# A change to a kernel

A Trainium2 kernel in raw Bass. Each change is traced through the code before it is run; then its result is given, and at the end why.

## The inputs

From the reference program:

~~~python
D_MODEL = 1024
BATCH = 1
SEQ = 256
DEPTH = 2
HEAD_DIM = 64
ATT_WIDTH = D_MODEL // 2
ATT_HEADS = ATT_WIDTH // HEAD_DIM
SG_WIDTH = D_MODEL // 4
SG_GROUPS = 4
SG_GROUP_DIM = SG_WIDTH // SG_GROUPS
CONV_WIDTH = D_MODEL // 4
MIX_WIDTH = ATT_WIDTH + SG_WIDTH + CONV_WIDTH
Q_OFF = 0
K_OFF = Q_OFF + ATT_WIDTH
V_OFF = K_OFF + ATT_WIDTH
SGU_OFF = V_OFF + ATT_WIDTH
SGV_OFF = SGU_OFF + SG_WIDTH
CA_OFF = SGV_OFF + SG_WIDTH
CG_OFF = CA_OFF + CONV_WIDTH
IN_COLS = CG_OFF + CONV_WIDTH
MOBA_BLOCK = 256
MOBA_TOPK = 3
Q_CHUNK = 128
SG_CHUNK = 128
CONV_TAPS = 31
ROPE_THETA = 10000.0
N_EXPERTS = 16
N_EXPERT_GROUPS = 4
EXPERTS_PER_GROUP = N_EXPERTS // N_EXPERT_GROUPS
TOP_K = 2
D_EXPERT = D_MODEL // 2
LN_EPS = 1e-5
NEG = -1e30
DEEPNORM_ALPHA = (2.0 * DEPTH) ** 0.25
DEEPNORM_BETA = (8.0 * DEPTH) ** -0.25
kernel_name = "hymba_moba_gmlp_conformer_grouped_moe"
_drawn_inputs = setup_inputs
def setup_inputs(seed: int = 0) -> dict:
    key = jax.random.key(seed)
    ks = jax.random.split(key, 24)
    f32 = jnp.float32
    nrm = lambda k, shape, sc: jax.random.normal(k, shape, f32) * sc
    gain = lambda k, shape: 1.0 + 0.02 * jax.random.normal(k, shape, f32)
    return {
        "x": jax.random.normal(ks[0], (BATCH, SEQ, D_MODEL), f32),
        "ln_in_g": gain(ks[1], (D_MODEL,)),
        "ln_in_b": nrm(ks[2], (D_MODEL,), 0.02),
        "w_in": nrm(ks[3], (DEPTH, D_MODEL, IN_COLS), D_MODEL ** -0.5),
        "w_out": nrm(ks[4], (DEPTH, MIX_WIDTH, D_MODEL), MIX_WIDTH ** -0.5 * DEEPNORM_BETA),
        "sg_ln_g": gain(ks[5], (DEPTH, SG_WIDTH)),
        "sg_ln_b": nrm(ks[6], (DEPTH, SG_WIDTH), 0.02),
        "sg_w": nrm(ks[7], (DEPTH, SG_GROUPS, SG_CHUNK, SG_CHUNK), SG_CHUNK ** -0.5),
        "sg_b": gain(ks[8], (DEPTH, SG_GROUPS, SG_CHUNK)),
        "conv_w": nrm(ks[9], (DEPTH, CONV_TAPS, CONV_WIDTH), CONV_TAPS ** -0.5),
        "conv_b": nrm(ks[10], (DEPTH, CONV_WIDTH), 0.02),
        "conv_ln_g": gain(ks[11], (DEPTH, CONV_WIDTH)),
        "conv_ln_b": nrm(ks[12], (DEPTH, CONV_WIDTH), 0.02),
        "ln_mix_g": gain(ks[13], (DEPTH, D_MODEL)),
        "ln_mix_b": nrm(ks[14], (DEPTH, D_MODEL), 0.02),
        "w_router": nrm(ks[15], (D_MODEL, N_EXPERTS), D_MODEL ** -0.5),
        "router_bias": nrm(ks[16], (N_EXPERTS,), 0.01),
        "w_gate": nrm(ks[17], (DEPTH, N_EXPERTS, D_MODEL, D_EXPERT), D_MODEL ** -0.5),
        "w_up": nrm(ks[18], (DEPTH, N_EXPERTS, D_MODEL, D_EXPERT), D_MODEL ** -0.5),
        "w_down": nrm(ks[19], (DEPTH, N_EXPERTS, D_EXPERT, D_MODEL), D_EXPERT ** -0.5 * DEEPNORM_BETA),
        "ln_ffn_g": gain(ks[20], (DEPTH, D_MODEL)),
        "ln_ffn_b": nrm(ks[21], (DEPTH, D_MODEL), 0.02),
    }
def setup_inputs(seed=0):
    import zlib
    import numpy as np
    out = dict(_drawn_inputs(seed))
    spreads = {}
    factors = {'sg_ln_g': 14.596,
     'sg_ln_b': 17.202,
     'sg_b': 4.627,
     'conv_b': 3.012,
     'conv_ln_g': 4.413,
     'conv_ln_b': 8.0}
    for name, (base, spread) in spreads.items():
        noise = np.random.default_rng([zlib.crc32(name.encode()), seed]).standard_normal(out[name].shape)
        drawn = base * np.exp(spread * noise) if base else spread * noise
        out[name] = __import__('jax').numpy.asarray(drawn.astype(out[name].dtype))
    for name, factor in factors.items():
        out[name] = (out[name] * factor).astype(out[name].dtype)
    return out
~~~

## The kernel

This version passes the check below. Parts that the changes do not touch are left out, as marked.

~~~python
import math
from contextlib import ExitStack
import numpy as np
import concourse.bass as bass
from concourse import mybir
ALU = mybir.AluOpType
ACT = mybir.ActivationFunctionType
AX_X = mybir.AxisListType.X
F32 = mybir.dt.float32
BF16 = mybir.dt.bfloat16
I32 = mybir.dt.int32
F32R = mybir.dt.float32r
P = 128
SEQ = 256
TB = SEQ // P
D = 1024
KC = D // P
DEPTH = 2
HD = 64
HEADS = 8
ATT = HEADS * HD
SG = 256
GROUPS = 4
CV = 256
CB = CV // P
TAPS = 31
PAD = TAPS - 1
EXPERTS = 16
EGROUPS = 4
PER_GROUP = EXPERTS // EGROUPS
DE = 512
FC = DE // P
PAIRS = EXPERTS // 2
SLOTS = 64
ROUNDS = SEQ // SLOTS
EPS = 1e-5
NEG = -1e30
ALPHA = (2.0 * DEPTH) ** 0.25
SCALE = HD ** -0.5
BANK = 512
UNIT = 4096
RING = 8
SLABS = 5 + 2
PAIR_UNITS = 6
LAYER_UNITS = SLABS + PAIR_UNITS * PAIRS
SLAB_COLS = [2048, 0, 512, 1536, 1024]
BODY = 4
TURNS = BODY * PAIR_UNITS // RING
ITERS = PAIRS // BODY
assert BODY * PAIR_UNITS % RING == 0
KEEP_START, KEEP_NORM, KEEP_MIX, KEEP_ROUTER, KEEP_SLOTS = 18, 17, 4, 12, 8
TR_ACT, TR_DVE = TB + 3, TB + 1
T_COS, T_SIN, T_IOTA, T_TIE, T_ID, T_BEFORE, T_MASK = 0, 64, 128, 192, 208, 336, 464
T_COLS = T_MASK + 256
OUT_CHUNKS = [4, 5, 6, 7, 0, 1, 2, 3]
SPLITS = 4
LN_TILES = 4 * TB
COL_NORMS = 2 * DEPTH
def constants():
    t = np.zeros((P, T_COLS), np.float32)
    half = HD // 2
    inv = (10000.0 ** (-np.arange(half, dtype=np.float64) / half)).astype(np.float32)
    ang = np.arange(SEQ, dtype=np.float32)[:, None] * inv[None, :]
    for b in range(TB):
        t[:, T_COS + b * half:T_COS + (b + 1) * half] = np.cos(ang[b * P:(b + 1) * P].astype(np.float64))
        t[:, T_SIN + b * half:T_SIN + (b + 1) * half] = np.sin(ang[b * P:(b + 1) * P].astype(np.float64))
    t[:, T_IOTA:T_IOTA + SLOTS] = 1 + np.arange(SLOTS)
    t[:, T_TIE:T_TIE + 16] = (np.arange(4)[None, :] < np.arange(4)[:, None]).reshape(-1)
    r = np.arange(P)
    t[:, T_ID:T_ID + P] = r[:, None] == r[None, :]
    t[:, T_BEFORE:T_BEFORE + P] = r[:, None] < r[None, :]
    t[:, T_MASK + P:T_MASK + 2 * P] = np.where(r[None, :] > r[:, None], np.float32(NEG), np.float32(0))
    return t
def trunk(nc, x, ln_in_g, ln_in_b, w_in, w_out, sg_ln_g, sg_ln_b, sg_w, sg_b, conv_w, conv_b,
          conv_ln_g, conv_ln_b, ln_mix_g, ln_mix_b, w_router, router_bias, w_gate, w_up, w_down,
          ln_ffn_g, ln_ffn_b, table, out):
    with ExitStack() as ctx:
        def sb(name, shape, dt=F32):
            return ctx.enter_context(nc.sbuf_tensor(name, [P] + shape, dt))
        def sem(name):
            return ctx.enter_context(nc.semaphore(name))
        bank = [ctx.enter_context(nc.psum_tensor(f"bank{i}", [P, BANK], F32)) for i in range(8)]
        ring = sb("ring", [RING, UNIT])
        h = sb("h", [TB, D])
        xT = sb("xT", [KC, SEQ])
        xT_at = nc.sbuf_base - 4 * KC * SEQ
        mix = sb("mix", [TB, D])
        normal = mix
        acc = mix
        area_a = sb("area_a", [3072])
        area_a_at = nc.sbuf_base - 4 * 3072
        area_b = sb("area_b", [3072])
        area_b_at = nc.sbuf_base - 4 * 3072
        uv = sb("uv", [TB, 2 * SG])
        v_rows = mix[:, :, 0:ATT]
        glu = sb("glu", [CB, PAD + SEQ])
        conv = mix[:, 0, 0:CB * SEQ].rearrange("p (c t) -> p c t", c=CB)
        ln_par = sb("ln_par", [2, D])
        col_par = sb("col_par", [COL_NORMS, 2, KC])
        sg_ln = sb("sg_ln", [DEPTH, 2, SG])
        cv_ln = sb("cv_ln", [DEPTH, 2, CV])
        sgwT = sb("sgwT", [DEPTH, GROUPS, P])
        sgbT = sb("sgbT", [DEPTH * GROUPS])
        tapsT = sb("tapsT", [CB, DEPTH * TAPS + DEPTH])
        w_rt = sb("w_rt", [KC, EXPERTS])
        r_bias = sb("r_bias", [EXPERTS])
        tab = sb("tab", [T_BEFORE])
        before_bf = sb("before_bf", [P], BF16)
# ... lines 109 to 140 left out
        back = [area_b[:, 1024 + 256 * i:1280 + 256 * i].rearrange("p (b t) -> p b t", b=TB) for i in range(2)]
        pick = area_b[:, 1536:1792].rearrange("p (b s) -> p b s", b=TB)
        pick_w = area_b[:, 1792:2048].rearrange("p (b s) -> p b s", b=TB)
        sgw_rows = area_a[:, 0:1024].rearrange("p (n s) -> p n s", n=DEPTH * GROUPS)
        taps_rows = area_a[0:DEPTH * TAPS + DEPTH, 1024:1280]
        sgb_rows = area_a[0:DEPTH * GROUPS, 1280:1408]
        orders = area_b[:, 0:3 * P]
# ... lines 148 to 152 left out
        w_split = [nc.alloc_sbuf_tensor_at(f"w_split{i}", [P, 2, BANK], F32R,
                                           offset=area_a_at + i * 4096 if i < 3 else area_b_at + 8192)
                   for i in range(SPLITS)]
        ident = tab[:, T_ID:T_ID + P]
# ... lines 157 to 219 left out
        class Pass:
            def __init__(self, name, used_sem, landed_sems, unit0, used0, pair0, rounds):
                self.unit0 = unit0
                self.load0 = unit0 if rounds == 1 and name == "main" else 0
                self.used0 = used0
                self.pair0 = pair0
                self.rounds = rounds
                self.used = used_sem
                self.landed = landed_sems
        def moe_sems(name):
            return {k: sem(f"{name}_{k}") for k in (
                "pick", "gathered", "pick_t", "xe", "back", "silu", "hid", "hid_t", "hidT", "down_half", "y", "comb", "added", "renumber")}
        main_sems = moe_sems("moe")
        passes = []
# ... lines 234 to 241 left out
        def unit_at(n):
            return ring[:, n % RING, :]
        def wait_unit(pe, n):
            pe.wait_ge(landed[n % RING], 16 * (n // RING + 1))
        def bcast_row(ap1d, n):
            return ap1d.rearrange("(a n) -> a n", a=1).to_broadcast([P, n])
        block = ctx.enter_context(nc.Block())
        @block.sync
        def _(sp):
# ... lines 251 to 258 left out
            def load_setup():
                sp.dma_start(ln_par[:, 0, :], bcast_row(ln_in_g, D)).then_inc(par_in, 16)
                sp.dma_start(ln_par[:, 1, :], bcast_row(ln_in_b, D)).then_inc(par_in, 16)
                sp.dma_start(taps_rows[0:DEPTH * TAPS, :], conv_w.rearrange("l k c -> (l k) c")).then_inc(setup_in, 16)
                sp.dma_start(taps_rows[DEPTH * TAPS:, :], conv_b).then_inc(setup_in, 16)
                sp.dma_start(sgb_rows, sg_b.rearrange("l g t -> (l g) t")).then_inc(setup_in, 16)
                sp.dma_start(sgw_rows, sg_w.rearrange("l g t s -> t (l g) s")).then_inc(setup_in, 16)
            def load_small():
                sp.dma_start(orders, table[:, T_BEFORE:T_COLS]).then_inc(small_in, 16)
                sp.dma_start(w_rt[:, :, :], w_router.rearrange("(p c) n -> p c n", c=KC)).then_inc(small_in, 16)
                sp.dma_start(r_bias[:, :], bcast_row(router_bias, EXPERTS)).then_inc(small_in, 16)
                for dst, g, s in ((sg_ln, sg_ln_g, sg_ln_b), (cv_ln, conv_ln_g, conv_ln_b)):
                    for i, src in enumerate((g, s)):
                        sp.dma_start(dst[:, :, i, :],
                                     src.rearrange("(a l) n -> a l n", a=1).to_broadcast([P, DEPTH, SG]))\
                          .then_inc(small_in, 16)
            def load_slab(l, i, n):
# ... lines 276 to 278 left out
                if i < 5:
                    src = w_in[l].rearrange("(p c) n -> p c n", c=KC)[:, :, SLAB_COLS[i]:SLAB_COLS[i] + BANK]
                else:
                    src = w_out[l].rearrange("(c p) n -> p c n", p=P)[:, :, (i - 5) * BANK:(i - 4) * BANK]
                if n == 0:
                    sp.dma_start(dst[:, :, CV:], src[:, :, CV:]).then_inc(first_half_in, 16)
                    sp.dma_start(dst[:, :, 0:CV], src[:, :, 0:CV]).then_inc(landed[0], 16)
                else:
                    sp.dma_start(dst, src).then_inc(landed[n % RING], 16)
            def load_pairs(l, ps, rnd, it):
                for j in range(BODY):
                    first = it * (2 * BODY) + 2 * j
                    for u in range(PAIR_UNITS):
                        k = PAIR_UNITS * j + u
                        turn = rnd * (ITERS * BODY * PAIR_UNITS) + it * (BODY * PAIR_UNITS)
                        sp.wait_ge(ps.used, turn + (ps.used0 + k - RING + 1))
                        half = u // 2 if u < 4 else u - 4
                        if u < 4:
                            w = (w_gate, w_up)[u % 2][l].rearrange("e (p c) n -> p e (c n)", c=KC)
                        else:
                            w = w_down[l].rearrange("e (p c) n -> p e (c n)", c=FC)
                        src = w[:, bass.ds(first, 2), half * 2048:(half + 1) * 2048]
# ... lines 301 to 303 left out
            for l in range(DEPTH):
                main, more = passes[l]
                for i in range(SLABS):
                    load_slab(l, i, l * LAYER_UNITS + i)
                    if l == 0 and i == 0:
                        load_setup()
                    if l == 0 and i == 1:
                        load_small()
                with sp.Fori(0, ITERS) as it:
# ... lines 313 to 327 left out
        def _(pe):
# ... lines 329 to 333 left out
                    pe.transpose(bank[3][:, cb * nt:(cb + 1) * nt], taps_rows[:, cb * P:(cb + 1) * P],
                                 ident[0:nt, 0:nt])
                pe.transpose(bank[3][:, 256:256 + DEPTH * GROUPS], sgb_rows,
                             ident[0:DEPTH * GROUPS, 0:DEPTH * GROUPS]).then_inc(setup_pe, 1)
                for n in range(DEPTH * GROUPS):
                    mm = pe.transpose(bank[6 + n // 4][:, (n % 4) * P:(n % 4 + 1) * P], sgw_rows[:, n, :], ident)
                    if n % 4 == 3:
                        mm.then_inc(setup_pe, 1)
            def keep_clock(at, n):
                for _ in range(n):
                    pe.matmul(bank[at][:, :], ones_bf[:, :], ones_bf[:, :].unsqueeze(1).to_broadcast([P, 4, P]),
                              start=True, stop=True)
            def turn(src, b):
                for half in range(2):
                    dst = bank[2 * b + half]
                    for c in range(4):
                        mm = pe.transpose(dst[:, c * P:(c + 1) * P], src[:, b, 4 * half + c::KC], ident)
                    mm.then_inc(tr_pe, 1)
            def wait_xT(l, stage, b):
                pe.wait_ge(tr_act, TR_ACT * l + (b + 1 if stage == 0 else TB + 2 + b))
                pe.wait_ge(tr_dve, TR_DVE * l + (b + 1 if stage == 0 else TB + b))
            def block_slab(n, b, dst):
                wait_unit(pe, n)
                w = unit_at(n).rearrange("p (c n) -> p c n", c=KC)
                for c in range(KC):
                    mm = pe.matmul(dst[:, :], xT[:, c, b * P:(b + 1) * P], w[:, c, :],
                                   start=c == 0, stop=c == KC - 1)
                if b == TB - 1:
                    mm.then_inc(used, 1)
                return mm
            def product(l, i, b):
                n, k0 = i // KC, i % KC
                if k0 % 4 == 0:
                    pe.wait_ge(x_lo_ready, 2 * TB * l + TB * (k0 // 4) + b + 1)
                pe.wait_ge(w_lo_ready, 2 * KC * l + i + 1)
                w = w_split[i % SPLITS]
                for k, (x, part) in enumerate(((x_hi, 0), (x_hi, 1), (x_lo, 0))):
                    mm = pe.matmul(bank[4 + 2 * b + n][:, :], x[:, k0, b * P:(b + 1) * P], w[:, part, :],
                                   start=k0 == 0 and k == 0, stop=k0 == KC - 1 and k == 2)
                    if k0 == KC - 1 and b == 0 and k == 0:
                        mm.then_inc(used, 1)
                if b == TB - 1:
                    mm.then_inc(chunk_used, 1)
                return mm
            def rows_slab(n, banks):
                for b in range(TB):
                    block_slab(n, b, bank[banks[b]])
            def experts(l, ps, rnd, it):
                s = ps.s
                pairs_before = rnd * PAIRS + it * BODY
                def nth(name, j, k=1, per=1):
                    pe.wait_ge(s[name], pairs_before * per + ((ps.pair0 + j) * per + k))
                def landed_unit(k):
                    at = (ps.unit0 + k) % RING
                    turns = rnd * (ITERS * TURNS * 16) + it * (TURNS * 16)
                    pe.wait_ge(ps.landed[at], turns + 16 * ((ps.load0 + k) // RING + 1))
                    return ring[:, at, :]
                def gather(j):
                    nth("pick", j, 1, 2)
                    for c in range(KC):
                        for b in range(TB):
                            mm = pe.matmul(bank[c // 4][:, (c % 4) * P:(c % 4 + 1) * P], h[:, b, c::KC],
                                           pick[:, b, :], start=b == 0, stop=b == TB - 1)
                        if c % 4 == 3:
                            mm.then_inc(s["gathered"], 1)
                    nth("pick", j, 2, 2)
                    if j >= 2:
                        nth("added", j - 2, 3, 4)
                    elif j == 1:
                        nth("back", 0)
                    for b in range(TB):
                        mm = pe.transpose(bank[7][:, b * P:(b + 1) * P], pick_w[:, b, :], ident)
                    mm.then_inc(s["pick_t"], 1)
                def gate_up(j):
                    for u in range(4):
                        if u % 2 == 0:
                            nth("xe", j, u // 2 + 1, 2)
                        w = landed_unit(PAIR_UNITS * j + u).rearrange("p (e c n) -> p e c n", e=2, c=4)
                        for c in range(4):
                            for e in range(2):
                                k = 4 * (u // 2) + c
                                mm = pe.matmul(bank[2 + u % 2][e * SLOTS:(e + 1) * SLOTS, :],
                                               xe[:, k, e * SLOTS:(e + 1) * SLOTS], w[:, e, c, :],
                                               start=k == 0, stop=k == KC - 1)
                        mm.then_inc(ps.used, 1)
                def turn_hid(j):
                    nth("hid", j)
                    for c in range(FC):
                        mm = pe.transpose(bank[2][:, c * P:(c + 1) * P], hid[:, c::FC], ident)
                    mm.then_inc(s["hid_t"], 1)
                def down(j):
                    nth("hidT", j)
                    for u in range(2):
                        w = landed_unit(PAIR_UNITS * j + 4 + u).rearrange("p (e c n) -> p e c n", e=2, c=2)
                        for n in range(2):
                            for c in range(2):
                                for e in range(2):
                                    k = 2 * u + c
                                    mm = pe.matmul(bank[5 + n][e * SLOTS:(e + 1) * SLOTS, :],
                                                   hidT[:, k, e * SLOTS:(e + 1) * SLOTS],
                                                   w[:, e, c, n * BANK:(n + 1) * BANK],
                                                   start=k == 0, stop=k == FC - 1)
                            if u == 1 and n == 0:
                                mm.then_inc(s["down_half"], 1)
                        mm.then_inc(ps.used, 1)
                def combine(j):
                    nth("back", min(j + 1, BODY - 1))
                    for k in range(4):
                        n, b = k // 2, k % 2
                        if b == 0:
                            nth("y", j, n + 1, 2)
                        if k == 1 and j:
                            nth("added", j - 1, 4, 4)
                        if k >= 2:
                            nth("added", j, k - 1, 4)
                        mm = pe.matmul(bank[(7, 4)[k % 2]][:, :], back[j % 2][:, b, :],
                                       y[:, n * BANK:(n + 1) * BANK], start=True, stop=True)
                        mm.then_inc(s["comb"], 1)
                gather(0)
                for j in range(BODY):
                    gate_up(j)
                    if j:
                        combine(j - 1)
                    elif j < BODY - 1:
                        gather(j + 1)
                    turn_hid(j)
                    if j and j < BODY - 1:
                        gather(j + 1)
                    down(j)
                combine(BODY - 1)
                nth("added", BODY - 1, 4, 4)
            pe.wait_ge(pool_const, 3)
            keep_clock(5, KEEP_START)
            pe.wait_ge(table_in, 16)
            for l in range(DEPTH):
                u0 = l * LAYER_UNITS
                if l:
                    keep_clock(5, KEEP_NORM)
                for b in range(TB):
                    pe.wait_ge(norm_ready, 2 * TB * l + b + 1)
                    turn(normal, b)
                wait_xT(l, 0, TB - 1)
                w = unit_at(u0).rearrange("p (c n) -> p c n", c=KC)
                for k in (2, 3, 0, 1):
                    if l == 0 and k == 2:
                        pe.wait_ge(first_half_in, 16)
                    elif k == (2, 0)[l == 0]:
                        wait_unit(pe, u0)
                    for c in range(KC):
                        mm = pe.matmul(bank[4 + k // 2][:, (k % 2) * SEQ:(k % 2 + 1) * SEQ],
                                       w[:, c, k * P:(k + 1) * P], xT[:, c, :], start=c == 0, stop=c == KC - 1)
                mm.then_inc(used, 1)
                if l == 0:
                    setup()
                rows_slab(u0 + 1, (0, 1))
                if l == 0:
                    pe.wait_ge(setup_copied, 1)
                rows_slab(u0 + 2, (2, 3))
                pe.wait_ge(conv_step, CB * TAPS * (l + 1))
                for b in range(TB):
                    for cb in range(CB):
                        mm = pe.transpose(bank[4][:, b * CV + cb * P:b * CV + (cb + 1) * P],
                                          conv[:, cb, b * P:(b + 1) * P], ident)
                mm.then_inc(convT_pe, 1)
                rows_slab(u0 + 3, (6, 7))
                pe.wait_ge(rot_done, 2 * TB * (l + 1))
                for b in range(TB):
                    for i in range(2):
                        for hp in range(HEADS // 2):
                            mm = pe.transpose(bank[2 * i + b][:, hp * P:(hp + 1) * P],
                                              qk_rows[:, b, i * ATT + hp * P:i * ATT + (hp + 1) * P], ident)
                        mm.then_inc(qkT_pe, 1)
                pe.wait_ge(conv_ln_done, TB * (l + 1))
                block_slab(u0 + 4, 0, bank[4]).then_inc(v0_pe, 1)
                pe.wait_ge(gelu_ready, TB * (l + 1))
                pe.wait_ge(qkT_act, 2 * l + 1)
                pe.wait_ge(qkT_dve, 2 * l + 1)
                for par in range(2):
                    pe.matmul(bank[6 + par][:, :], ident_bf[:, :],
                              mask_bf[:, P:2 * P].unsqueeze(1).to_broadcast([P, 4, P]), start=True, stop=False,
                              skip_group_check=True)
                for hp in range(HEADS // 2):
                    for par in range(2):
                        q = slice(par * HD, (par + 1) * HD)
                        mm = pe.matmul(bank[6 + par][:, hp * P:(hp + 1) * P], qkT[q, 0, hp, 0:P], qkT[q, 1, hp, 0:P],
# ... lines 519 to 543 left out
                for g in range(6):
                    pe.wait_ge(prob_ready, 3 * l + g // 2 + 1)
                    for i in range(4):
                        src = prob0[:, 4 * g + i, :] if g < 2 else prob1[:, 2 * g - 4 + i // 2, (i % 2) * P:(i % 2 + 1) * P]
                        mm = pe.transpose(bank[(g + 6) % 8][:, i * P:(i + 1) * P], src, ident)
                    mm.then_inc(probT_pe, 1)
# ... lines 550 to 583 left out
                for b in range(TB):
                    pe.wait_ge(norm_ready, 2 * TB * l + TB + b + 1)
                    turn(normal, b)
                    if b == 0:
                        keep_clock(5, KEEP_MIX)
                if l == 0:
                    pe.wait_ge(small_in, 16 * 7)
# ... lines 591 to 595 left out
                mm.then_inc(router_pe, 1)
                keep_clock(7, KEEP_ROUTER)
                pe.wait_ge(mask_ready, l + 1)
                pe.wait_ge(casts, 3)
# ... lines 600 to 603 left out
                pe.matmul(bank[5][:, 32:48], ones_bf[:, :], mask_row[:, 1, :], start=False, stop=True)\
                  .then_inc(before_pe, 1)
                keep_clock(7, KEEP_SLOTS)
                main, more = passes[l]
                pe.wait_ge(h_ready, 2 * TB * (l + 1))
# ... lines 609 to 617 left out
        def _(act):
            def next_params(gain, shift, free_after):
                act.wait_ge(h_ready, free_after)
                act.dma_start(ln_par[:, 0, :], bcast_row(gain, D)).then_inc(par_in, 16)
                act.dma_start(ln_par[:, 1, :], bcast_row(shift, D)).then_inc(par_in, 16)
            def scaled_columns(stage, norm, parts):
                for b, half in parts:
                    act.wait_ge(tr_pe, 4 * stage + 2 * b + half + 1)
                    for i in range(4):
                        c = 4 * half + i
                        ins = act.activation(xT[:, c, b * P:(b + 1) * P], bank[2 * b + half][:, i * P:(i + 1) * P],
                                             ACT.Identity, scale=col_par[:, norm, 0, c:c + 1],
                                             bias=col_par[:, norm, 1, c:c + 1])
                    ins.then_inc(tr_act, 1)
            def w_high(l, i):
                n = l * LAYER_UNITS + 5 + i // KC
                if i % KC == 0:
                    act.wait_ge(landed[n % RING], 16 * (n // RING + 1))
                if i >= SPLITS:
                    act.wait_ge(chunk_used, 2 * KC * l + i - SPLITS + 1)
                c = OUT_CHUNKS[i % KC]
                act.activation(w_split[i % SPLITS][:, 0, :], unit_at(n)[:, c * BANK:(c + 1) * BANK], ACT.Copy)\
                   .then_inc(w_hi_ready, 1)
            def x_high(l):
                for half in range(2):
                    for b in range(TB):
                        act.wait_ge(tr_pe, 4 * (3 * l + 1) + TB * half + b + 1)
                        act.activation(x_hi[:, 4 * half:4 * half + 4, b * P:(b + 1) * P],
                                       bank[(5 + 2 * b, b)[half]][:, :].rearrange("p (c t) -> p c t", c=4), ACT.Copy)\
                           .then_inc(x_hi_ready, 1)
            def experts(l, ps, rnd, it):
                s = ps.s
                pairs_before = rnd * PAIRS + it * BODY
                units_before = pairs_before * PAIR_UNITS
                def nth(name, j, k=1, per=1):
                    act.wait_ge(s[name], pairs_before * per + ((ps.pair0 + j) * per + k))
                def tokens(j):
                    for half in range(2):
                        nth("gathered", j, half + 1, 2)
                        act.activation(xe[:, 4 * half:4 * half + 4, :],
                                       bank[half][:, :].rearrange("p (c s) -> p c s", c=4), ACT.Copy)\
                           .then_inc(s["xe"], 1)
                    nth("pick_t", j)
                    act.activation(back[j % 2], bank[7][:, 0:SEQ].rearrange("p (b t) -> p b t", b=TB), ACT.Copy)\
                       .then_inc(s["back"], 1)
                tokens(0)
                for j in range(BODY):
                    act.wait_ge(ps.used, units_before + (ps.used0 + PAIR_UNITS * j + 4))
                    act.activation(silu, bank[2][:, :], ACT.Silu).then_inc(s["silu"], 1)
                    if j < BODY - 1:
                        tokens(j + 1)
                    for n in range(2):
                        if n == 0:
                            nth("down_half", j)
                        else:
                            act.wait_ge(ps.used, units_before + (ps.used0 + PAIR_UNITS * (j + 1)))
                        act.activation(y[:, n * BANK:(n + 1) * BANK], bank[5 + n][:, :], ACT.Copy)\
# ... lines 675 to 677 left out
            for l in range(DEPTH):
# ... lines 679 to 694 left out
                for qb in range(TB):
                    act.wait_ge(max_ready, TB * l + qb + 1)
                    for hd in range(HEADS):
                        if qb == 0:
                            src, dst = bank[6 + hd % 2][:, (hd // 2) * P:(hd // 2 + 1) * P], prob0[:, hd, :]
                        else:
                            src = bank[2 * (hd // 4) + hd % 2][:, (hd // 2 % 2) * SEQ:(hd // 2 % 2 + 1) * SEQ]
                            dst = prob1[:, hd, :]
# ... lines 703 to 733 left out
            def inverse_deviations(n):
                for _ in range(n):
                    i = norms[0]
                    norms[0] += 1
                    pool.wait_ge(ln_var, i + 1)
                    pool.tensor_tensor(rstd[:, i:i + 1], var_eps[:, i:i + 1], half_neg[:, :], ALU.pow)\
                        .then_inc(ln_rstd, 1)
# ... lines 741 to 749 left out
            def gain_and_shift(b, first):
                pool.wait_ge(norm_ready, first + b + 1)
                pool.wait_ge(par_in, 32 * (first // TB + 1))
                pool.tensor_tensor(h[:, b, :], normal[:, b, :], ln_par[:, 0, :], ALU.mult).then_inc(gain_step, 1)
                products[0] += 1
                pool.wait_ge(gain_step, products[0])
                pool.tensor_tensor(h[:, b, :], h[:, b, :], ln_par[:, 1, :], ALU.add).then_inc(h_ready, 1)
            def rotate(l, i):
                for b in range(TB):
                    pool.wait_ge(rot_products, 2 * TB * l + 2 * i + b + 1)
                    a = by_cos[b].rearrange("p (h x d) -> p h x d", h=HEADS, x=2)
                    s = by_sin[b].rearrange("p (h x d) -> p h x d", h=HEADS, x=2)
                    o = qk_rows[:, b, i * ATT:(i + 1) * ATT].rearrange("p (h x d) -> p h x d", h=HEADS, x=2)
                    pool.tensor_tensor(o[:, :, 0, :], a[:, :, 0, :], s[:, :, 1, :], ALU.subtract)
                    pool.tensor_tensor(o[:, :, 1, :], a[:, :, 1, :], s[:, :, 0, :], ALU.add).then_inc(rot_done, 1)
# ... lines 765 to 780 left out
        def _(dve):
            steps = [0]
            def step(ins):
                steps[0] += 1
                ins.then_inc(dve_step, 1)
                dve.wait_ge(dve_step, steps[0])
            norms = [0]
            def norm_stats(src, b, width):
                parts = max(1, width // BANK)
                w = width // parts
                for k in range(parts):
                    ins = dve.bn_stats(stats[:, b, k, :], src[:, k * w:(k + 1) * w])
                step(ins)
                return norm_variance(b, parts)
            def norm_variance(b, parts):
                i = norms[0]
                norms[0] += 1
                step(dve.bn_aggr(mv[:, b, :], stats[:, b, 0:parts, :]))
                dve.tensor_scalar(var_eps[:, i:i + 1], mv[:, b, 1:2], EPS, None, ALU.add).then_inc(ln_var, 1)
                return i
            def norm_apply(i, src, dst, b, gain, shift, signal):
                step(dve.scalar_tensor_tensor(out=dst, in0=src, scalar=mv[:, b, 0:1], in1=gain,
                                              op0=ALU.subtract, op1=ALU.mult))
                dve.wait_ge(ln_rstd, i + 1)
                dve.scalar_tensor_tensor(out=dst, in0=dst, scalar=rstd[:, i:i + 1], in1=shift,
                                         op0=ALU.mult, op1=ALU.add).then_inc(signal, 1)
            def norm_center(i, src, b):
                dve.wait_ge(ln_rstd, i + 1)
                dve.tensor_scalar(normal[:, b, :], src, mv[:, b, 0:1], rstd[:, i:i + 1], ALU.subtract, ALU.mult)\
                   .then_inc(norm_ready, 1)
            def layer_norms(src, dst, gain, shift, width, signal):
                i = [norm_stats(src(b), b, width) for b in range(TB)]
                for b in range(TB):
                    norm_apply(i[b], src(b), dst(b), b, gain, shift, signal)
            def scaled_columns(stage, norm, blocks=range(TB)):
                for b in blocks:
                    dve.wait_ge(tr_pe, 4 * stage + 2 * b + 2)
                    for c in range(4):
                        ins = dve.tensor_scalar(xT[:, 4 + c, b * P:(b + 1) * P], bank[2 * b + 1][:, c * P:(c + 1) * P],
                                                col_par[:, norm, 0, 4 + c:5 + c], col_par[:, norm, 1, 4 + c:5 + c],
                                                ALU.mult, ALU.add)
                    ins.then_inc(tr_dve, 1)
            def w_low(l, i):
                dve.wait_ge(w_hi_ready, 2 * KC * l + i + 1)
                w, c = w_split[i % SPLITS], OUT_CHUNKS[i % KC]
                dve.tensor_tensor(w[:, 1, :], unit_at(l * LAYER_UNITS + 5 + i // KC)[:, c * BANK:(c + 1) * BANK],
                                  w[:, 0, :].bitcast(F32), ALU.subtract).then_inc(w_lo_ready, 1)
            def x_low(l):
                for half in range(2):
                    dve.wait_ge(tr_pe, 4 * (3 * l + 1) + 3 + half)
                    for b in range(TB):
                        dve.wait_ge(x_hi_ready, 2 * TB * l + TB * half + b + 1)
                        dve.tensor_tensor(x_lo[:, 4 * half:4 * half + 4, b * P:(b + 1) * P],
                                          bank[(5 + 2 * b, b)[half]][:, :].rearrange("p (c t) -> p c t", c=4),
                                          x_hi[:, 4 * half:4 * half + 4, b * P:(b + 1) * P].bitcast(F32), ALU.subtract)\
                           .then_inc(x_lo_ready, 1)
            def over_sums(l, qb, h0, h1):
                dve.wait_ge(exp_done, 2 * HEADS * l + HEADS * qb + h1)
                step(dve.reciprocal(row_inv[:, qb, h0:h1], row_sum[:, qb, h0:h1]))
                e = (prob0, prob1)[qb][:, h0:h1, :]
                dve.tensor_tensor(e, e, row_inv[:, qb, h0:h1].unsqueeze(2).to_broadcast([P, h1 - h0, (qb + 1) * P]),
                                  ALU.mult).then_inc(prob_ready, 1)
            def residual(l, b, n):
                half = h[:, b, n * BANK:(n + 1) * BANK]
                step(dve.scalar_tensor_tensor(out=half, in0=half, scalar=ALPHA, in1=bank[4 + 2 * b + n][:, :],
                                              op0=ALU.mult, op1=ALU.add))
                return dve.bn_stats(stats[:, b, n, :], half)
            def rotary_products(l, i):
                for b in range(TB):
                    src = bank[2 * i + b][:, :].rearrange("p (h d) -> p h d", d=HD // 2)
                    if i == 1:
                        dve.wait_ge(rot_done, 2 * TB * l + b + 1)
                    for t0, dst in ((T_COS, by_cos[b]), (T_SIN, by_sin[b])):
                        angle = tab[:, t0 + b * 32:t0 + (b + 1) * 32].unsqueeze(1).to_broadcast([P, 16, 32])
                        ins = dve.tensor_tensor(dst.rearrange("p (h d) -> p h d", d=HD // 2), src, angle, ALU.mult)
                    ins.then_inc(rot_products, 1)
# ... lines 857 to 866 left out
                                       r_bias[:, :].unsqueeze(1).to_broadcast([P, TB, EXPERTS]), ALU.add))
                def ranks(v, n, m, dst):
                    them = v.rearrange("p (g j) -> p g j", j=m).unsqueeze(2).to_broadcast([P, n, m, m])
                    one = v.rearrange("p (g j) -> p g j", j=m).unsqueeze(3).to_broadcast([P, n, m, m])
                    c0 = cmp[:, 0, 0:n * m * m].rearrange("p (g i j) -> p g i j", i=m, j=m)
                    c1 = cmp[:, 1, 0:n * m * m].rearrange("p (g i j) -> p g i j", i=m, j=m)
                    dve.tensor_tensor(c0, them, one, ALU.is_gt)
                    step(dve.tensor_tensor(c1, them, one, ALU.is_equal))
                    step(dve.tensor_tensor(c1, c1, tie.unsqueeze(1).to_broadcast([P, n, m, m]), ALU.mult))
                    step(dve.tensor_tensor(c0, c0, c1, ALU.add))
                    step(dve.tensor_reduce(dst, c0, AX_X, ALU.add))
                ranks(bi, TB * EGROUPS, PER_GROUP, ra.rearrange("p (g j) -> p g j", j=PER_GROUP))
                dve.tensor_scalar(se, ra, 2.0, None, ALU.is_lt)
                step(dve.scalar_tensor_tensor(out=ex, in0=ra, scalar=2.0, in1=bi, op0=ALU.is_lt, op1=ALU.mult))
                step(dve.tensor_reduce(gsum[:, 0, :], ex.rearrange("p (g j) -> p g j", j=PER_GROUP), AX_X, ALU.add))
                ranks(gsum[:, 0, :], TB, EGROUPS, gsum[:, 1, :].rearrange("p (g j) -> p g j", j=EGROUPS))
                chosen = mask_row[:, :, :].rearrange("p b (g j) -> p (b g) j", j=PER_GROUP)
                dve.scalar_tensor_tensor(out=chosen, in0=gsum[:, 1, :].unsqueeze(2).to_broadcast([P, TB * EGROUPS, PER_GROUP]),
                                         scalar=1.0, in1=se.rearrange("p (g j) -> p g j", j=PER_GROUP),
                                         op0=ALU.is_lt, op1=ALU.mult).then_inc(mask_ready, 1)
                dve.wait_ge(mask_ready, l + 1)
                step(dve.tensor_tensor(ra, mask_row[:, :, :].rearrange("p b e -> p (b e)"), sc, ALU.mult))
                step(dve.tensor_reduce(wsum[:, 0, :], rank[:, :, :], AX_X, ALU.add))
                step(dve.reciprocal(wsum[:, 1, :], wsum[:, 0, :]))
                for b in range(TB):
                    dve.tensor_scalar(gate[:, :, b, :], rank[:, b, :].rearrange("p (i e) -> p i e", e=2),
                                      wsum[:, 1, b:b + 1], None, ALU.mult)
                dve.wait_ge(before_pe, l + 1)
                for b in range(TB):
                    dve.scalar_tensor_tensor(out=slot[:, :, b, :],
                                             in0=bank[5][:, b * 16:(b + 1) * 16].rearrange("p (i e) -> p i e", e=2), scalar=1.0,
                                             in1=mask_row[:, b, :].rearrange("p (i e) -> p i e", e=2),
                                             op0=ALU.add, op1=ALU.mult)
                dve.tensor_reduce(fullest[:, l:l + 1], bank[5][:, 32:48], AX_X, ALU.max).then_inc(routed, 1)
                dve.wait_ge(routed, l + 1)
            def experts(l, ps, rnd, it):
                s = ps.s
                pairs_before = rnd * PAIRS + it * BODY
                units_before = pairs_before * PAIR_UNITS
                def nth(name, j, k=1, per=1):
                    dve.wait_ge(s[name], pairs_before * per + ((ps.pair0 + j) * per + k))
                def picks(j):
                    if j:
                        nth("pick_t", j - 1)
                    elif ps.rounds > 1:
                        dve.wait_ge(s["renumber"], rnd + 1)
                    pair = it * BODY + j
                    nums = slot[:, bass.ds(pair, 1), :, :].rearrange("p i b e -> p (i b e)")
                    wts = gate[:, bass.ds(pair, 1), :, :].rearrange("p i b e -> p (i b e)")
                    p3 = pick.rearrange("p b (e s) -> p (b e) s", e=2)
                    w3 = pick_w.rearrange("p b (e s) -> p (b e) s", e=2)
                    dve.tensor_tensor(p3, iota.unsqueeze(1).to_broadcast([P, 4, SLOTS]),
                                      nums.unsqueeze(2).to_broadcast([P, 4, SLOTS]), ALU.is_equal)\
                       .then_inc(s["pick"], 1)
                    nth("pick", j, 1, 2)
                    dve.tensor_tensor(w3, p3, wts.unsqueeze(2).to_broadcast([P, 4, SLOTS]), ALU.mult)\
                       .then_inc(s["pick"], 1)
                def add_back(j):
                    for k in range(4):
                        n, b = k // 2, k % 2
                        nth("comb", j, k + 1, 4)
                        a = acc[:, b, n * BANK:(n + 1) * BANK]
                        dve.tensor_tensor(a, a, bank[(7, 4)[k % 2]][:, :], ALU.add).then_inc(s["added"], 1)
                picks(0)
                for j in range(BODY):
                    if j < BODY - 1:
                        picks(j + 1)
                    nth("silu", j)
                    dve.tensor_tensor(hid, silu, bank[3][:, :], ALU.mult).then_inc(s["hid"], 1)
                    if j:
                        add_back(j - 1)
                    nth("hid_t", j)
                    dve.tensor_copy(hidT, bank[2][:, :].rearrange("p (c s) -> p c s", c=FC)).then_inc(s["hidT"], 1)
                add_back(BODY - 1)
                nth("added", BODY - 1, 4, 4)
            x_norm = []
            for b in range(TB):
                dve.wait_ge(x_in[b], 16)
                x_norm.append(norm_stats(h[:, b, :], b, D))
            for b in range(TB):
                norm_center(x_norm[b], h[:, b, :], b)
            dve.wait_ge(col_par_in, 16 * 6)
            for l in range(DEPTH):
                scaled_columns(3 * l, 2 * l)
                if l == 0:
                    dve.wait_ge(setup_pe, DEPTH + 1)
                    nt = DEPTH * TAPS + DEPTH
                    dve.tensor_copy(tapsT[:, :, :], bank[3][:, 0:CB * nt].rearrange("p (c k) -> p c k", c=CB))
                    dve.tensor_copy(sgbT[:, :], bank[3][:, 256:256 + DEPTH * GROUPS])
                    for n in range(DEPTH):
                        ins = dve.tensor_copy(sgwT[:, n, :, :], bank[6 + n][:, :].rearrange("p (g t) -> p g t", g=GROUPS))
                    ins.then_inc(setup_copied, 1)
                    dve.wait_ge(setup_copied, 1)
                    dve.wait_ge(pool_const, 3)
                dve.wait_ge(sig_ready, l + 1)
                dve.tensor_tensor(glu[:, :, PAD:PAD + SEQ], bank[4][:, :].rearrange("p (c t) -> p c t", c=CB),
                                  conv_sig, ALU.mult).then_inc(glu_ready, 1)
                dve.wait_ge(glu_ready, l + 1)
                dve.wait_ge(h_ready, 2 * TB * l + TB)
                for k in range(TAPS):
                    for cb in range(CB):
                        n = CB * k + cb
                        tap = tapsT[:, cb, l * TAPS + k:l * TAPS + k + 1]
                        src = glu[:, cb, k:k + SEQ]
                        if k == 0:
                            ins = dve.tensor_scalar(conv[:, cb, :], src, tap,
                                                    tapsT[:, cb, DEPTH * TAPS + l:DEPTH * TAPS + l + 1], ALU.mult, ALU.add)
                        else:
                            dve.wait_ge(conv_step, CB * TAPS * l + n - 1)
                            ins = dve.scalar_tensor_tensor(out=conv[:, cb, :], in0=src, scalar=tap,
                                                           in1=conv[:, cb, :], op0=ALU.mult, op1=ALU.add)
                        ins.then_inc(conv_step, 1)
                if l == 0:
                    dve.wait_ge(small_in, 16 * 7)
                    dve.tensor_copy(before_bf[:, :], orders[:, 0:P]).then_inc(casts, 1)
                    dve.tensor_copy(ident_bf[:, :], ident).then_inc(casts, 1)
                    dve.tensor_copy(mask_bf[:, :], orders[:, P:3 * P]).then_inc(casts, 1)
                    dve.wait_ge(casts, 3)
                dve.wait_ge(used, l * LAYER_UNITS + 2)
                rotary_products(l, 0)
                dve.wait_ge(used, l * LAYER_UNITS + 3)
                rotary_products(l, 1)
                dve.wait_ge(convT_pe, l + 1)
                layer_norms(lambda b: bank[4][:, b * CV:(b + 1) * CV], lambda b: mix[:, b, ATT + SG:D],
                            cv_ln[:, l, 0, :], cv_ln[:, l, 1, :], CV, conv_ln_done)
                for b in range(TB):
                    dve.wait_ge(qkT_pe, 4 * l + 2 * b + 2)
                    dve.tensor_copy(qkT[:, 1, :, b * P:(b + 1) * P],
                                    bank[2 + b][:, :].rearrange("p (c t) -> p c t", c=4)).then_inc(qkT_dve, 1)
                dve.wait_ge(gelu_ready, TB * (l + 1))
                layer_norms(lambda b: uv[:, b, SG:2 * SG], lambda b: uv[:, b, SG:2 * SG],
                            sg_ln[:, l, 0, :], sg_ln[:, l, 1, :], SG, sgv_ready)
                for qb in range(TB):
                    for i in range((2, 4)[qb]):
                        dve.wait_ge(scores_pe, 6 * l + 2 * qb + i + 1)
                        if qb == 0:
                            src = bank[6 + i][:, :].rearrange("p (h k) -> p h k", h=4)
                            dst = row_max[:, 0, i::2]
                        else:
                            src = bank[i][:, :].rearrange("p (h k) -> p h k", h=2)
                            dst = row_max[:, 1, 4 * (i // 2) + i % 2:4 * (i // 2) + i % 2 + 3:2]
# ... lines 1008 to 1033 left out
                for b in range(TB):
                    if b == 0:
                        dve.wait_ge(proj_pe, l + 1)
                    else:
                        dve.wait_ge(chunk_used, 2 * KC * (l + 1))
                    step(residual(l, b, 1))
# ... lines 1040 to 1053 left out
                if l < DEPTH - 1:
                    norm = [norm_stats(acc[:, b, :], b, D) for b in range(TB)]
                    for b in range(TB):
                        norm_center(norm[b], acc[:, b, :], b)
                else:
                    dve.wait_ge(par_in, 32 * (2 * l + 3))
                    layer_norms(lambda b: acc[:, b, :], lambda b: h[:, b, :], ln_par[:, 0, :], ln_par[:, 1, :], D,
                                result_ready)
_ORDER = ["x", "ln_in_g", "ln_in_b", "w_in", "w_out", "sg_ln_g", "sg_ln_b", "sg_w", "sg_b", "conv_w", "conv_b",
          "conv_ln_g", "conv_ln_b", "ln_mix_g", "ln_mix_b", "w_router", "router_bias", "w_gate", "w_up", "w_down",
          "ln_ffn_g", "ln_ffn_b"]
def kernel(**inputs):
# ... lines 1066 to 1069 left out
    for name in _ORDER:
        a = np.ascontiguousarray(inputs[name])
        arrays[f"in_{name}"] = a
        args.append(nc.dram_tensor(f"in_{name}", a.shape, mybir.dt.from_np(a.dtype), kind="ExternalInput").ap())
    arrays["in_table"] = constants()
    args.append(nc.dram_tensor("in_table", (P, T_COLS), F32, kind="ExternalInput").ap())
    args.append(nc.dram_tensor("out_0", (1, SEQ, D), F32, kind="ExternalOutput").ap())
    trunk(nc, *args)
    r = run_bass_kernel_spmd(nc, [arrays], core_ids=[0])
    return r.results[0]["out_0"]
~~~

## The check

Each version is built for the chip and then run in the instruction-level simulator with its race detector on. The run must end, and the outputs must be finite and agree with the reference within bounds. A version can fail by a data race, a semaphore race, a deadlock, NaN or inf, wrong values, a read of memory that it has not written, or a refusal by the build. The simulator fills memory that was never written with NaN and refuses most reads of bytes that still belong to an earlier tile.

## Change 1, to the kernel above

~~~diff
--- before.py
+++ after.py
@@ -48,7 +48,7 @@
 TURNS = BODY * PAIR_UNITS // RING
 ITERS = PAIRS // BODY
 assert BODY * PAIR_UNITS % RING == 0
-KEEP_START, KEEP_NORM, KEEP_MIX, KEEP_ROUTER, KEEP_SLOTS = 18, 17, 4, 12, 8
+KEEP_START, KEEP_NORM, KEEP_MIX, KEEP_ROUTER, KEEP_SLOTS = 18, 17, 9, 12, 6
 TR_ACT, TR_DVE = TB + 3, TB + 1
 T_COS, T_SIN, T_IOTA, T_TIE, T_ID, T_BEFORE, T_MASK = 0, 64, 128, 192, 208, 336, 464
 T_COLS = T_MASK + 256
@@ -388,14 +388,17 @@
                     turns = rnd * (ITERS * TURNS * 16) + it * (TURNS * 16)
                     pe.wait_ge(ps.landed[at], turns + 16 * ((ps.load0 + k) // RING + 1))
                     return ring[:, at, :]
-                def gather(j):
-                    nth("pick", j, 1, 2)
-                    for c in range(KC):
+                def gather(j, halves=(0, 1)):
+                    if 0 in halves:
+                        nth("pick", j, 1, 2)
+                    for c in range(4 * halves[0], 4 * halves[-1] + 4):
                         for b in range(TB):
                             mm = pe.matmul(bank[c // 4][:, (c % 4) * P:(c % 4 + 1) * P], h[:, b, c::KC],
                                            pick[:, b, :], start=b == 0, stop=b == TB - 1)
                         if c % 4 == 3:
                             mm.then_inc(s["gathered"], 1)
+                    if 1 not in halves:
+                        return
                     nth("pick", j, 2, 2)
                     if j >= 2:
                         nth("added", j - 2, 3, 4)
@@ -407,6 +410,8 @@
                 def gate_up(j):
                     for u in range(4):
                         if u % 2 == 0:
+                            if j == 0 and u == 2:
+                                gather(0, (1,))
                             nth("xe", j, u // 2 + 1, 2)
                         w = landed_unit(PAIR_UNITS * j + u).rearrange("p (e c n) -> p e c n", e=2, c=4)
                         for c in range(4):
@@ -436,12 +441,14 @@
                             if u == 1 and n == 0:
                                 mm.then_inc(s["down_half"], 1)
                         mm.then_inc(ps.used, 1)
-                def combine(j):
+                def combine(j, parts=range(4)):
                     nth("back", min(j + 1, BODY - 1))
-                    for k in range(4):
+                    for k in parts:
                         n, b = k // 2, k % 2
                         if b == 0:
                             nth("y", j, n + 1, 2)
+                        if k == 0 and j == BODY - 1:
+                            nth("added", j - 1, 3, 4)
                         if k == 1 and j:
                             nth("added", j - 1, 4, 4)
                         if k >= 2:
@@ -449,16 +456,22 @@
                         mm = pe.matmul(bank[(7, 4)[k % 2]][:, :], back[j % 2][:, b, :],
                                        y[:, n * BANK:(n + 1) * BANK], start=True, stop=True)
                         mm.then_inc(s["comb"], 1)
-                gather(0)
+                gather(0, (0,))
                 for j in range(BODY):
                     gate_up(j)
-                    if j:
+                    if j == 0:
+                        gather(1, (0,))
+                    elif j < BODY - 1:
                         combine(j - 1)
+                    else:
+                        combine(j - 1, (0, 1))
+                    turn_hid(j)
+                    if j == 0:
+                        gather(1, (1,))
                     elif j < BODY - 1:
                         gather(j + 1)
-                    turn_hid(j)
-                    if j and j < BODY - 1:
-                        gather(j + 1)
+                    else:
+                        combine(j - 1, (2, 3))
                     down(j)
                 combine(BODY - 1)
                 nth("added", BODY - 1, 4, 4)
@@ -921,8 +934,8 @@
                     nth("pick", j, 1, 2)
                     dve.tensor_tensor(w3, p3, wts.unsqueeze(2).to_broadcast([P, 4, SLOTS]), ALU.mult)\
                        .then_inc(s["pick"], 1)
-                def add_back(j):
-                    for k in range(4):
+                def add_back(j, parts=range(4)):
+                    for k in parts:
                         n, b = k // 2, k % 2
                         nth("comb", j, k + 1, 4)
                         a = acc[:, b, n * BANK:(n + 1) * BANK]
@@ -934,9 +947,11 @@
                     nth("silu", j)
                     dve.tensor_tensor(hid, silu, bank[3][:, :], ALU.mult).then_inc(s["hid"], 1)
                     if j:
-                        add_back(j - 1)
+                        add_back(j - 1, (0, 1) if j == BODY - 1 else range(4))
                     nth("hid_t", j)
                     dve.tensor_copy(hidT, bank[2][:, :].rearrange("p (c s) -> p c s", c=FC)).then_inc(s["hidT"], 1)
+                    if j == BODY - 1:
+                        add_back(j - 1, (2, 3))
                 add_back(BODY - 1)
                 nth("added", BODY - 1, 4, 4)
             x_norm = []
~~~

### Trace

1. Hunks in diff order.
- Constants: `KEEP_MIX` 4 to 9 (`keep_clock(5, ...)`, bank 5) and `KEEP_SLOTS` 8 to 6 (`keep_clock(7, ...)`, bank 7).
- PE `gather(j, halves)`: banks 0, 1 and 7; reads `h`, `pick`, `pick_w`; semaphores `pick`, `gathered`, `pick_t`, `added`, `back`.
- PE `gate_up`: at j=0, u=2 it calls `gather(0, (1,))` between units that accumulate in banks 2 and 3.
- PE `combine(j, parts)`: banks 7 and 4, a new wait `nth("added", j - 1, 3, 4)` at k=0 of pair 3.
- PE main loop: gather(0) and gather(1) are split, combine(2) is split around `turn_hid(3)`.
- DVE `add_back(j, parts)` and its call sites: pair 2's last two adds move after the `hidT` copy of pair 3; `acc`, `comb`, `added`.

2. Keep-clock counts. Could bank 5 still have a reader when the nine matmuls run? They follow `pe.wait_ge(norm_ready, ...)` for b=0. Bank 5 is `bank[4 + 2*b + n]` for b=0, n=1, and `residual` reads it under `step(...)` before block 0 can be normalised. Bank 7 is block 1's counterpart and both blocks' `norm_ready` waits precede `KEEP_SLOTS`. Only repeat counts change, and those results are not printed as read anywhere.

3. PE order, written out with BODY=4:
- gather0a; gate_up(0) units 0, 1; gather0b; units 2, 3; gather1a; turn_hid(0); gather1b; down(0).
- gate_up(1); combine(0); turn_hid(1); gather2; down(1).
- gate_up(2); combine(1); turn_hid(2); gather3; down(2).
- gate_up(3); combine(2) k=0,1; turn_hid(3); combine(2) k=2,3; down(3); combine(3).

4. Index check for `range(4 * halves[0], 4 * halves[-1] + 4)`: (0,) gives 0..3, (1,) gives 4..7, (0,1) gives 0..7. Each pair still makes two `gathered` increments, at c=3 and c=7, and one `pick_t`. ACT `tokens(0)` waits 1, 2, then `pick_t` 1; `tokens(1)` waits 3, 4, then 2. Counts agree with `per=2` and `per=1`.

5. Is bank 1 free when gather0b writes it? In a later body the last reader is ACT `tokens(3)`, half 1, and `nth("xe", 3, 2, 2)` in the previous gate_up(3) waited for it. In a first body the write only moves later. Bank 7: the earlier body ends with `nth("added", BODY - 1, 4, 4)`, so DVE's reads of it are over. Closed.

6. Does removing `pick` count 2 from in front of gate_up(0) unit 0 expose banks 2 or 3, or `xe`? Unit 0 still waits `nth("xe", 0, 1, 2)`, which follows gathered 1, which follows pick 1. Pick comes after DVE's routing and `dve.wait_ge(routed, l + 1)`, so that engine's earlier reads of banks 2 and 3 have been issued and its queue is FIFO. ACT's reads of bank 2 from the router transpose precede its `xe` copy in its own strict FIFO. The waits before the router matmuls are in left-out lines. The removed wait guards `pick_w`, which gather0b still waits on itself. ACT writes `xe[:, 4:8]` only after gathered 2, which follows units 0 and 1 on PE, and those read k=0..3: disjoint bytes.

7. Open accumulation across gather0b: units 0 and 1 leave groups open in banks 2 and 3 (stop at k=7). The Trainium skill's PSUM page confines a `first_mm` clear to the bank of its output and the quadrants written. gather0b writes banks 1 and 7 only, so partial sums in 2 and 3 survive.

8. `pick` overwritten too soon? DVE `picks(1)` waits `nth("pick_t", 0)`. That increment sits on the transpose after gather0b's matmuls, and the skill's TensorE page says matmuls start and complete in program order. So both halves have read `pick`. For pair 1, `picks(2)` waits `pick_t` of pair 1, at the end of gather1b, after both halves again.

9. Pair 1. gather1a writes bank 0 after `xe` 1 and bank 1 waits after `xe` 2, both taken in gate_up(0). `tokens(1)` rewrites `xe` after gathered 3, which follows all of gate_up(0). gather1b waits `pick` 4 and `nth("back", 0)` before bank 7, so ACT has read pair 0's transpose.
   Cycle? turn_hid(0) needs hid(0): DVE does picks(1) (needs pick_t 0, already issued), then silu(0). ACT issues silu(0) after `used` 4, before `tokens(1)`. gather1b needs nothing from hid_t onward. ACT's y(0) waits `down_half`, which comes after gather1b. No cycle.

10. Pairs 1 and 2 (middle trips): PE and DVE orders equal the earlier version: `combine(j - 1)`, `turn_hid(j)`, `gather(j + 1)`. gather3 waits `added` count 4·1+3 = 7, made by the full `add_back(1)`. The special split applies only at j=3.

11. Pair 3. PE combine(2) k=0: waits back(3), y(2,1); bank 7 was last written by gather3's transposes, read by ACT under back(3). k=1: `added` 8. DVE: hid(3), then adds 9 and 10, on comb 9 and 10. PE turn_hid(3) waits hid(3), which DVE issues before those adds. DVE waits hid_t(3), copies `hidT`, then waits comb 11. PE k=2 waits y(2,2) and `added` 9; k=3 waits 10: both made before DVE waits on hid_t(3). down(3) waits hidT(3), which DVE makes before waiting on comb 11. No cycle either way.

12. Who protects bank 7 from combine(3) k=0, now that add 11 comes after `hidT`? The old guard came through hidT; now `nth("added", j - 1, 3, 4)` asks 4·2+3 = 11, exactly DVE's read of bank 7 for k=2. Bank 4 at k=1 asks 12. Then k=2 asks 13, k=3 asks 14. Covered.

13. `acc` read-modify-write on DVE, which the skill says needs a semaphore between same-engine write and read. add_back(3) k=0 waits comb 13, issued after PE saw added 11, so chunk (0,0) add 9 is done. k=1: comb 14 after added 12. k=2: comb 15 after added 13, so add 11 is done. k=3: comb 16 after 14, so add 12 is done. For pair 2's own adds, k=2's comb 11 follows added 9, past add 7.

14. `y` and banks 5, 6. ACT writes y(3) first half after `down_half` of pair 3, issued after combine(2) k=2,3, so all reads of y(2) are complete. down(3) writes banks 5 and 6 after PE waited y(2,1) and y(2,2). The tail of the `y` copy is left out, but any wait there on combine(2) would be met before down(3). Bank 2 between parts of combine(2): turn_hid(3) follows hid(3), which follows silu(3), ACT's read. `hidT` is rewritten after hid_t(3), itself behind down(2) on PE.

15. Body boundary: PE and DVE both finish on `added` 16; the next gather0a writes bank 0 after `xe` of pair 3 was waited. `back[0]` is rewritten by tokens(0) only after a `pick_t` behind combine(2). Unit order and `ps.used` increments are unchanged, so the loads and ring counts hold.

16. Weighing. Each semaphore touched keeps one producer engine and the same total per body, so no wait can be met by a foreign increment. The riskiest access is combine(3) k=0 on bank 7, no longer ordered through `hidT`; `nth("added", j - 1, 3, 4)` closes it. The printed lines give no failure; a pass is forecast.

Verdict before the run: it passes the check (chance of passing: 94 in 100).

### Result

The version passed the check.

## Why change 1 passed

A near version failed with a data race:

~~~text
PsumBankConflict: PSUM bank conflict (core 0): PE WRITE(bank7) and the earlier DVE READ(bank7) both use PSUM bank 7, partitions 0-31, and nothing orders them: the earlier instruction is DVE instruction #233 and engine PE is only synchronized with DVE instructions through #232.
Prior Instruction I-4906 : DVE TensorTensor wait:S[moe_comb]>=R[DVE_tmp_4903] out=[dt.float32@mix_set+512:[[2048, 128], [1, 512]]] in=[dt.float32@mix_set+512:[[2048, 128], [1, 512]], dt.float32@bank7_set:[[512, 128], [1, 512]]] op=AluOpType.add  update:S[moe_added]++1
[cut]
~~~

From that version to this one:

~~~diff
--- before.py
+++ after.py
@@ -448,4 +448,6 @@
                         if b == 0:
                             nth("y", j, n + 1, 2)
+                        if k == 0 and j == BODY - 1:
+                            nth("added", j - 1, 3, 4)
                         if k == 1 and j:
                             nth("added", j - 1, 4, 4)
~~~

The place most easily broken is bank 7 at `combine(BODY - 1)`, k=0. For pair 3 the change makes DVE copy `hidT` first and run `add_back(j - 1, (2, 3))` afterwards. The wait on `hidT` in `down(3)` therefore no longer tells PE that DVE has read bank 7 for pair 2's k=2. Before the change it did: the whole `add_back(j - 1)` stood in front of the `hidT` copy on DVE's queue.

In the new order the line `nth("added", j - 1, 3, 4)` under `if k == 0 and j == BODY - 1` does this work. It asks for 4·2+3 = 11 in the first body, and the eleventh `added` is the increment of that very read.

The near version differs only in lacking these two lines. Its message names a PE write to bank 7 against an earlier DVE read, a TensorTensor add waiting on `moe_comb` and updating `moe_added`, with PE synchronized only through the DVE instruction before it. The `mix_set+512` operand is the n=1, b=0 chunk, that is k=2, whose bank is 7. The next PE write there is likely combine(3) k=0; the message does not print the PE instruction. The rule, that two engines on one bank and quadrant must be ordered, stands in the message and on the Trainium skill's PSUM page.

On a chip. No chip run of this version is shown, and a pass in the simulator leaves that open.

The trace in hindsight. The forecast was right. Step 12 decided it: it asked who protects bank 7 once add 11 follows the `hidT` copy, and closed it with count 11, matching the near version's fault. Recounted: `added` 11 at k=0, 12 at k=1, 13 and 14 after, and 7 for gather3 all hold. Step 6 noted left-out waits before the router matmuls, and step 14 the left-out tail of the `y` copy; the pass settles both for the simulator. Step 2's claim that the keep-clock results are not read covers printed lines only.

To carry over. When a consumer's reads are moved behind a signal that another engine used as proof of those reads, look for the next write to each bank they read and check that a wait now covers the moved read.
